# A change to a kernel

A Trainium2 kernel in Tile. Each change is traced through the code before it is run; then its result is given, and at the end why.

## The inputs

From the reference program:

~~~python
D_MODEL = 2048
BATCH = 1
SEQ = 256
DEPTH = 1
HEAD_DIM = 128
N_HEADS = D_MODEL // HEAD_DIM
N_HEADS_SB = N_HEADS // 2
N_HEADS_DIL = N_HEADS - N_HEADS_SB
D_SB = N_HEADS_SB * HEAD_DIM
D_DIL = N_HEADS_DIL * HEAD_DIM
QKV_WIDTH = 3 * (D_SB + D_DIL)
DILATED_BRANCHES = ((128, 1), (512, 4), (2048, 16))
QUERY_BLOCK = 128
D_FF = 5504
CONV_WIDTH = 3
ROPE_THETA = 10000.0
RMS_EPS = 1e-6
kernel_name = 'hybrid_stickbreaking_dilated_convffn_layer'
_drawn_inputs = setup_inputs
def setup_inputs(seed: int = 0) -> dict:
    key = jax.random.key(seed)
    ks = jax.random.split(key, 16)
    f32 = jnp.float32
    def gain(k, n):
        return 1.0 + 0.05 * jax.random.normal(k, (DEPTH, n), f32)
    return {
        'x': jax.random.normal(ks[0], (BATCH, SEQ, D_MODEL), f32),
        'pre_mix_gain': gain(ks[1], D_MODEL),
        'post_mix_gain': gain(ks[2], D_MODEL),
        'pre_ffn_gain': gain(ks[3], D_MODEL),
        'post_ffn_gain': gain(ks[4], D_MODEL),
        'w_in': jax.random.normal(ks[5], (DEPTH, D_MODEL, QKV_WIDTH), f32) * D_MODEL ** -0.5,
        'sb_out_gain': gain(ks[6], D_SB),
        'dil_out_gain': gain(ks[7], D_DIL),
        'w_out': jax.random.normal(ks[8], (DEPTH, D_SB + D_DIL, D_MODEL), f32) * (D_SB + D_DIL) ** -0.5,
        'w_up': jax.random.normal(ks[9], (DEPTH, D_MODEL, 2 * D_FF), f32) * D_MODEL ** -0.5,
        'conv_w': jax.random.normal(ks[10], (DEPTH, CONV_WIDTH, 2 * D_FF), f32) * CONV_WIDTH ** -0.5,
        'conv_b': 0.02 * jax.random.normal(ks[11], (DEPTH, 2 * D_FF), f32),
        'w_down': jax.random.normal(ks[12], (DEPTH, D_FF, D_MODEL), f32) * D_FF ** -0.5,
    }
def setup_inputs(seed=0):
    import zlib
    import numpy as np
    out = dict(_drawn_inputs(seed))
    spreads = {}
    factors = {'conv_b': 3.435}
    for name, (base, spread) in spreads.items():
        noise = np.random.default_rng([zlib.crc32(name.encode()), seed]).standard_normal(out[name].shape)
        drawn = base * np.exp(spread * noise) if base else spread * noise
        out[name] = __import__('jax').numpy.asarray(drawn.astype(out[name].dtype))
    for name, factor in factors.items():
        out[name] = (out[name] * factor).astype(out[name].dtype)
    return out
~~~

## The kernel

This version passes the check below.

~~~python
from contextlib import ExitStack
import numpy as np
import concourse.bass as bass
import concourse.tile as tile
from concourse import mybir
from concourse._compat import with_exitstack
F32 = mybir.dt.float32
F32R = mybir.dt.float32r
BF16 = mybir.dt.bfloat16
AF = mybir.ActivationFunctionType
ALU = mybir.AluOpType
PSUM = bass.MemoryType.PSUM
P = 128
D = 2048
S = 256
KT = D // P
NH = 16
DFF = 5504
FT = DFF // P
EPS = 1e-6
RAW_BUFS = 5
SCALE = 128.0 ** -0.5
NEG = -1e30
C_ID, C_TRI, C_LNC, C_COS, C_SIN, C_MSK, C_END = 0, 128, 256, 640, 896, 1152, 1280
P_PRE, P_HEAD, P_FFN, P_CW, P_CB, P_END = 0, 16, 32, 48, 48 + 258, 48 + 258 + 86
@with_exitstack
def layer_kernel(ctx: ExitStack, tc: tile.TileContext, a, out: bass.AP):
    nc = tc.nc
    V, A, T, G = nc.vector, nc.scalar, nc.tensor, nc.gpsimd
    cpool = ctx.enter_context(tc.tile_pool(name="cpool", bufs=1))
    wpool = ctx.enter_context(tc.tile_pool(name="wpool", bufs=3))
    small = ctx.enter_context(tc.tile_pool(name="small", bufs=4))
    ps_mm = ctx.enter_context(tc.tile_pool(name="ps_mm", bufs=4, space=PSUM))
    ps_at = ctx.enter_context(tc.tile_pool(name="ps_at", bufs=4, space=PSUM))
    HALF = 1024
    def load(src, w):
        raws = []
        for lo in range(0, w, HALF):
            n = min(HALF, w - lo)
            raw = wpool.tile([P, n], F32, tag="raw", name="raw", bufs=RAW_BUFS, padded_shape=[P, HALF])
            nc.sync.dma_start(raw, src[:, lo:lo + n])
            raws.append(raw)
        return raws
    def split(raws):
        parts = []
        for raw in raws:
            n = raw.shape[1]
            wh = wpool.tile([P, n], F32R, tag="wh", name="wh", bufs=4, padded_shape=[P, HALF])
            wl = wpool.tile([P, n], F32R, tag="wl", name="wl", bufs=4, padded_shape=[P, HALF])
            A.copy(wh, raw)
            V.tensor_tensor(wl, raw, wh.bitcast(F32), op=ALU.subtract)
            parts.append((wh, wl))
        return parts
    def mm_stationary(ps, parts, hi, lo):
        for i, (wh, wl) in enumerate(parts):
            for j in range(8):
                k = 8 * i + j
                ws = wh[:, j * P:(j + 1) * P]
                T.matmul(ps, ws, hi[:, k, :], start=(k == 0), stop=False)
                T.matmul(ps, ws, lo[:, k, :], start=False, stop=False)
            for j in range(8):
                k = 8 * i + j
                T.matmul(ps, wl[:, j * P:(j + 1) * P], hi[:, k, :], start=False, stop=(k == KT - 1))
    def mm_moving(ps, parts, hi, lo, k0, first, last):
        for i, (wh, wl) in enumerate(parts):
            n = wh.shape[1] // 512
            for t in range(2):
                ts = slice(t * P, (t + 1) * P)
                for j in range(n):
                    k = k0 + 2 * i + j
                    ws = wh[:, j * 512:(j + 1) * 512]
                    T.matmul(ps[t], hi[:, k, ts], ws, start=(first and i == 0 and j == 0), stop=False)
                    T.matmul(ps[t], lo[:, k, ts], ws, start=False, stop=False)
                for j in range(n):
                    k = k0 + 2 * i + j
                    T.matmul(ps[t], hi[:, k, ts], wl[:, j * 512:(j + 1) * 512], start=False,
                             stop=(last and i == len(parts) - 1 and j == n - 1))
    def rstd_of(v, n):
        l = small.tile([P, n], F32, tag=f"rl{n}", name="rl")
        A.activation(l, v, AF.Ln)
        r0 = small.tile([P, n], F32, tag=f"r0{n}", name="r0")
        A.activation(r0, l, AF.Exp, scale=-0.5)
        q = small.tile([P, n], F32, tag=f"rq{n}", name="rq")
        V.tensor_tensor(q, r0, r0, op=ALU.mult)
        V.tensor_tensor(q, q, v, op=ALU.mult)
        V.tensor_scalar(q, q, -0.5, 1.5, op0=ALU.mult, op1=ALU.add)
        r = small.tile([P, n], F32, tag=f"rr{n}", name="rr")
        V.tensor_tensor(r, r0, q, op=ALU.mult)
        return r
    chunks = []
    for g in range(4):
        for kq in range(4):
            chunks.append(("v", g, kq, a["w_v"][g, kq], 2048))
        for h in range(4 * g, 4 * g + 4):
            for s in range(2):
                chunks.append(("qk", h, s, a["w_qk"][h, s], 2048))
    for c0, c1 in ((0, 1), (2, 3)):
        for c, kqs in ((c0, (0, 1, 2)), (c1, (0, 1, 2)), (c0, (3,)), (c1, (3,))) if c0 == 0 else ((2, (0, 1, 2, 3)), (3, (0, 1, 2, 3))):
            for kq in kqs:
                chunks.append(("out", c, kq, a["w_o"][c, kq], 2048))
    for j in range(FT):
        for s in range(2):
            chunks.append(("up", j, s, a["w_up"][j, s], 2048))
    NDK = (FT + 3) // 4
    for c in range(4):
        for kq in range(NDK):
            n = min(4, FT - 4 * kq)
            chunks.append(("down", c, kq, a["w_dn"][c, :, kq * 2048:kq * 2048 + n * 512], n * 512))
    raws, parts_of = {}, {}
    LOADS, SPLITS = 2, 1
    def ahead(i):
        while len(raws) < min(len(chunks), i + 1 + LOADS):
            j = len(raws)
            raws[j] = load(chunks[j][3], chunks[j][4])
        while len(parts_of) < min(len(chunks), i + 1 + SPLITS):
            j = len(parts_of)
            parts_of[j] = split(raws[j])
        return parts_of[i]
    par = cpool.tile([P, P_END], F32, name="par")
    A.dma_start(par, a["par"])
    cst = cpool.tile([P, C_END], F32, name="cst")
    x1 = cpool.tile([P, 2, D], F32, name="x1")
    hT = [cpool.tile([P, KT, S], F32R, tag=f"hT{i}", name=f"hT{i}") for i in range(2)]
    ident = cst[:, C_ID:C_ID + P]
    phA = tc.tile_pool(name="phA", bufs=2)
    apool = phA.__enter__()
    mix = [apool.tile([P, NH, S], F32R, name=f"mix{i}", bufs=1) for i in range(2)]
    mg = apool.tile([P, 2, D], F32, name="mg", bufs=1)
    gbc = apool.tile([P, D], F32, name="gbc", bufs=1)
    raws[0] = None
    for p4 in range(4):
        xt = wpool.tile([P, 4, S], F32, tag="raw", name="xt", bufs=RAW_BUFS)
        nc.sync.dma_start(xt, a["xT"][:, p4 * 4 * S:(p4 + 1) * 4 * S].rearrange("p (k s) -> p k s", k=4))
        if p4 == 0:
            raws[0] = load(chunks[0][3], chunks[0][4])
        for j in range(4):
            k = 4 * p4 + j
            gp = par[:, P_PRE + k:P_PRE + k + 1]
            A.activation(hT[0][:, k, :], xt[:, j, :], AF.Copy, scale=gp)
            V.scalar_tensor_tensor(hT[1][:, k, :], xt[:, j, :], gp, hT[0][:, k, :].bitcast(F32), op0=ALU.mult, op1=ALU.subtract)
    A.dma_start(cst, a["cst"])
    A.dma_start(x1, a["x"].rearrange("(t p) d -> p t d", p=P))
    negones = cpool.tile([P, P], F32, name="negones")
    G.memset(negones, -1.0)
    ones = cpool.tile([P, P], F32, name="ones")
    G.memset(ones, 1.0)
    idb = cpool.tile([P, P], BF16, name="idb")
    mskb = cpool.tile([P, P], BF16, name="mskb")
    G.tensor_copy(idb, ident)
    G.tensor_copy(mskb, cst[:, C_MSK:C_MSK + P])
    ss = small.tile([P, 2], F32, tag="ssx", name="ssx", bufs=1)
    for t in range(2):
        A.activation(mg[:, t, :], x1[:, t, :], AF.Square, accum_out=ss[:, t:t + 1])
    v0 = small.tile([P, 2], F32, tag="vx", name="vx", bufs=1)
    V.tensor_scalar(v0, ss, 1.0 / D, EPS, op0=ALU.mult, op1=ALU.add)
    r0_ = rstd_of(v0, 2)
    rstd1 = cpool.tile([P, 2], F32, name="rstd1")
    V.tensor_copy(rstd1, r0_)
    def along_rows(r, name):
        ps = ps_at.tile([P, S], F32, tag="at", name=name)
        for t in range(2):
            dg = small.tile([P, P], F32, tag="diag", name="diag", bufs=1)
            V.tensor_scalar(dg, ident, r[:, t:t + 1], None, op0=ALU.mult)
            T.matmul(ps[:, t * P:(t + 1) * P], ones, dg, start=True, stop=True)
        return ps
    rB = apool.tile([P, 2, S], F32, name="rB", bufs=1)
    rps = along_rows(rstd1, "rps")
    V.tensor_scalar(rB[:, 0, :], rps, SCALE, None, op0=ALU.mult)
    V.tensor_copy(rB[:, 1, :], rps)
    cosR = apool.tile([P, 2, S], F32, name="cosR", bufs=1)
    sinR = apool.tile([P, 2, S], F32, name="sinR", bufs=1)
    for s in range(2):
        V.tensor_tensor(cosR[:, s, :], cst[:, C_COS:C_COS + S], rB[:, s, :], op=ALU.mult)
        V.tensor_tensor(sinR[:, s, :], cst[:, C_SIN:C_SIN + S], rB[:, s, :], op=ALU.mult)
    vts = {}
    def finish_head(h, at, den):
        vt = vts[h // 4]
        hc = slice((h % 4) * P, (h % 4 + 1) * P)
        po = ps_at.tile([P, 2, P], F32, tag="at", name="po")
        T.matmul(po[:, 0, :], at[:, 0:P], vt[:, 0, hc], start=True, stop=True)
        T.matmul(po[:, 1, :], at[:, P:2 * P], vt[:, 0, hc], start=True, stop=False)
        T.matmul(po[:, 1, :], at[:, 2 * P:3 * P], vt[:, 1, hc], start=False, stop=True)
        hs = small.tile([P, 2], F32, tag="hs", name="hs")
        for t in range(2):
            jk = apool.tile([P, P], F32, tag="jk", name="jk")
            A.activation(jk, po[:, t, :], AF.Square, accum_out=hs[:, t:t + 1])
        v = small.tile([P, 2], F32, tag="hv", name="hv")
        if den is None:
            V.tensor_scalar(v, hs, 1.0 / P, EPS, op0=ALU.mult, op1=ALU.add)
        else:
            e2 = small.tile([P, 2], F32, tag="e2", name="e2")
            V.scalar_tensor_tensor(e2, den, EPS, den, op0=ALU.mult, op1=ALU.mult)
            V.scalar_tensor_tensor(v, hs, 1.0 / P, e2, op0=ALU.mult, op1=ALU.add)
        r = rstd_of(v, 2)
        on = apool.tile([P, 2, P], F32, tag="on", name="on")
        for t in range(2):
            V.tensor_scalar(on[:, t, :], po[:, t, :], r[:, t:t + 1], None, op0=ALU.mult)
        yield
        pt = ps_at.tile([P, S], F32, tag="at", name="pt")
        for t in range(2):
            T.transpose(pt[:, t * P:(t + 1) * P], on[:, t, :], ident)
        gp = par[:, P_HEAD + h:P_HEAD + h + 1]
        A.activation(mix[0][:, h, :], pt, AF.Copy, scale=gp)
        V.scalar_tensor_tensor(mix[1][:, h, :], pt, gp, mix[0][:, h, :].bitcast(F32), op0=ALU.mult, op1=ALU.subtract)
    def stick_head(h, ps):
        qk = apool.tile([P, 2, S], F32, tag="qk", name="qk", bufs=3)
        V.tensor_tensor(qk, ps, rB, op=ALU.mult)
        yield
        z = ps_at.tile([P, 3 * P], F32, tag="at", name="z")
        T.matmul(z[:, 0:S], qk[:, 1, 0:P], qk[:, 0, :], start=True, stop=False, skip_group_check=True)
        T.matmul(z[:, S:3 * P], qk[:, 1, P:S], qk[:, 0, P:S], start=False, stop=False, skip_group_check=True)
        T.matmul(z[:, 0:P], idb, mskb, start=False, stop=False, skip_group_check=True)
        T.matmul(z[:, S:3 * P], idb, mskb, start=False, stop=True, skip_group_check=True)
        e = apool.tile([P, 3 * P], F32, tag="t15", name="e", bufs=3)
        A.activation(e, z, AF.Abs)
        A.activation(e, e, AF.Exp, scale=-1.0)
        A.activation(e, e, AF.Ln, bias=1.0)
        sp = apool.tile([P, 3 * P], F32, tag="t15", name="sp", bufs=3)
        V.scalar_tensor_tensor(sp, z, 0.0, e, op0=ALU.max, op1=ALU.add)
        yield
        T.matmul(z, cst[:, C_TRI:C_TRI + P], sp, start=False, stop=False, skip_group_check=True)
        T.matmul(z[:, P:S], negones, sp[:, S:3 * P], start=False, stop=True, skip_group_check=True)
        at = apool.tile([P, 3 * P], F32, tag="atw", name="atw", bufs=3)
        A.activation(at, z, AF.Exp)
        yield
        yield from finish_head(h, at, None)
    def dilated_head(h, ps):
        rot = apool.tile([P, 2, S], F32, tag="t2", name="rot", bufs=3)
        A.copy(rot[0:64], ps[64:128])
        A.copy(rot[64:128], ps[0:64])
        qk = apool.tile([P, 2, S], F32, tag="qk", name="qk", bufs=3)
        V.tensor_tensor(qk, ps, cosR, op=ALU.mult)
        V.tensor_tensor(rot, rot, sinR, op=ALU.mult)
        V.tensor_tensor(qk, qk, rot, op=ALU.add)
        yield
        z = ps_at.tile([P, 3 * P], F32, tag="at", name="z")
        T.matmul(z[:, 0:P], qk[:, 0, 0:P], qk[:, 1, 0:P], start=True, stop=True)
        T.matmul(z[:, P:3 * P], qk[:, 0, P:S], qk[:, 1, :], start=True, stop=True)
        sm = apool.tile([P, 3 * P], F32, tag="t15", name="sm", bufs=3)
        m = small.tile([P, 2], F32, tag="m", name="m")
        den = small.tile([P, 2], F32, tag="den", name="den")
        for t, cs in ((0, slice(0, P)), (1, slice(P, 3 * P))):
            V.tensor_tensor_reduce(sm[:, cs], z[:, cs], cst[:, C_LNC + cs.start:C_LNC + cs.stop], scale=1.0, scalar=NEG,
                                   op0=ALU.add, op1=ALU.max, accum_out=m[:, t:t + 1])
        V.tensor_scalar(m, m, -1.0, None, op0=ALU.mult)
        for t, cs in ((0, slice(0, P)), (1, slice(P, 3 * P))):
            A.activation(sm[:, cs], sm[:, cs], AF.Exp, bias=m[:, t:t + 1], accum_out=den[:, t:t + 1])
        yield
        pt = ps_at.tile([P, 3 * P], F32, tag="at", name="ptw")
        for i in range(3):
            T.transpose(pt[:, i * P:(i + 1) * P], sm[:, i * P:(i + 1) * P], ident)
        at = apool.tile([P, 3 * P], F32, tag="atw", name="atw", bufs=3)
        A.copy(at, pt)
        yield
        yield from finish_head(h, at, den)
    class Rows:
        def __init__(self, dst, name):
            self.dst = dst
            self.ss = small.tile([P, 2, 4], F32, tag="ss" + name, name="ss" + name, bufs=1)
        def take(self, ps, t, c):
            cs = slice(c * 512, (c + 1) * 512)
            V.tensor_tensor(self.dst[:, t, cs], ps, gbc[:, cs], op=ALU.mult)
            jk = wpool.tile([P, 512], BF16, tag="jks", name="jks", bufs=1)
            A.activation(jk, ps, AF.Square, accum_out=self.ss[:, t, c:c + 1])
        def rstd(self):
            v = small.tile([P, 2], F32, tag="rv", name="rv")
            for t in range(2):
                jk = small.tile([P, 4], F32, tag="rj", name="rj")
                V.tensor_scalar(jk, self.ss[:, t, :], 1.0 / D, EPS, op0=ALU.mult, op1=ALU.add, accum_out=v[:, t:t + 1])
            return rstd_of(v, 2)
    active = []
    def step():
        for gen in list(active):
            if next(gen, "end") == "end":
                active.remove(gen)
    mm = {}
    rows = None
    up_u = {}
    r2B = None
    yt = None
    phB = None
    conv = None
    for i, (kind, p, s, _, w) in enumerate(chunks):
        parts = ahead(i)
        if kind == "v":
            if s == 0:
                mm["v"] = [ps_mm.tile([P, 512], F32, tag="mm", name="mmv") for _ in range(2)]
            mm_moving(mm["v"], parts, hT[0], hT[1], 4 * s, s == 0, s == 3)
            if s == 3:
                vts[p] = apool.tile([P, 2, 512], F32, tag="vt", name="vt")
                for t in range(2):
                    A.activation(vts[p][:, t, :], mm["v"][t], AF.Copy, scale=rstd1[:, t:t + 1])
        elif kind == "qk":
            if s == 0:
                mm["qk"] = ps_mm.tile([P, 2, S], F32, tag="mm", name="mmqk")
            mm_stationary(mm["qk"][:, s, :], parts, hT[0], hT[1])
            if s == 1:
                active.append(stick_head(p, mm["qk"]) if p < 8 else dilated_head(p, mm["qk"]))
        elif kind == "out":
            if s == 0:
                mm["out", p] = [ps_mm.tile([P, 512], F32, tag="mm", name="mmo") for _ in range(2)]
                if rows is None:
                    nc.sync.dma_start(gbc, a["gpost"][0:1, :].partition_broadcast(P))
                    rows = Rows(mg, "o")
            mm_moving(mm["out", p], parts, mix[0], mix[1], 4 * s, s == 0, s == 3)
            if s == 3:
                for t in range(2):
                    rows.take(mm["out", p][t], t, p)
            if p == 3 and s == 3:
                r = rows.rstd()
                for c in range(4):
                    cs = slice(c * 512, (c + 1) * 512)
                    for t in range(2):
                        V.scalar_tensor_tensor(x1[:, t, cs], mg[:, t, cs], r[:, t:t + 1], x1[:, t, cs], op0=ALU.mult, op1=ALU.add)
                    for b in range(2):
                        pt = ps_at.tile([P, 2, S], F32, tag="at", name="pth")
                        for j in range(2):
                            k = 4 * c + 2 * b + j
                            for t in range(2):
                                T.transpose(pt[:, j, t * P:(t + 1) * P], x1[:, t, k * P:(k + 1) * P], ident)
                        for j in range(2):
                            k = 4 * c + 2 * b + j
                            gp = par[:, P_FFN + k:P_FFN + k + 1]
                            A.activation(hT[0][:, k, :], pt[:, j, :], AF.Copy, scale=gp)
                            V.scalar_tensor_tensor(hT[1][:, k, :], pt[:, j, :], gp, hT[0][:, k, :].bitcast(F32),
                                                   op0=ALU.mult, op1=ALU.subtract)
                ss2 = small.tile([P, 2], F32, tag="ssx", name="ss2", bufs=1)
                for t in range(2):
                    A.activation(mg[:, t, :], x1[:, t, :], AF.Square, accum_out=ss2[:, t:t + 1])
                v2 = small.tile([P, 2], F32, tag="vx", name="v2", bufs=1)
                V.tensor_scalar(v2, ss2, 1.0 / D, EPS, op0=ALU.mult, op1=ALU.add)
                r2 = rstd_of(v2, 2)
                r2B = cpool.tile([P, S], F32, name="r2B")
                V.tensor_copy(r2B, along_rows(r2, "r2ps"))
                phA.__exit__(None, None, None)
                phB = ctx.enter_context(tc.tile_pool(name="phB", bufs=2))
                yt = [phB.tile([P, FT, S], F32R, name=f"yt{i}", bufs=1) for i in range(2)]
        elif kind == "up":
            ps = ps_mm.tile([P, S], F32, tag="mm", name="mmu")
            mm_stationary(ps, parts, hT[0], hT[1])
            f = FT * s + p
            cw = lambda n: par[:, P_CW + 3 * f + n:P_CW + 3 * f + n + 1]
            u = phB.tile([P, S], F32, tag="u", name="u")
            V.tensor_tensor(u, ps, r2B, op=ALU.mult)
            cv = phB.tile([P, S], F32, tag=f"cv{s}", name="cv")
            A.activation(cv, u, AF.Identity, scale=cw(2), bias=par[:, P_CB + f:P_CB + f + 1])
            V.scalar_tensor_tensor(cv[:, 1:], u[:, :S - 1], cw(1), cv[:, 1:], op0=ALU.mult, op1=ALU.add)
            V.scalar_tensor_tensor(cv[:, 2:], u[:, :S - 2], cw(0), cv[:, 2:], op0=ALU.mult, op1=ALU.add)
            if s == 0:
                A.activation(cv, cv, AF.Gelu_apprx_tanh)
                conv = cv
            else:
                V.tensor_tensor(cv, conv, cv, op=ALU.mult)
                A.copy(yt[0][:, p, :], cv)
                V.tensor_tensor(yt[1][:, p, :], cv, yt[0][:, p, :].bitcast(F32), op=ALU.subtract)
        else:
            if s == 0:
                mm["dn"] = [ps_mm.tile([P, 512], F32, tag="mm", name="mmd") for _ in range(2)]
                if p == 0:
                    gbc = cpool.tile([P, D], F32, tag="hT1", name="gbc2", padded_shape=[P, KT * S])
                    nc.sync.dma_start(gbc, a["gpost"][1:2, :].partition_broadcast(P))
                    fg = cpool.tile([P, 2, D], F32, tag="hT0", name="fg")
                    rows = Rows(fg, "d")
            mm_moving(mm["dn"], parts, yt[0], yt[1], 4 * s, s == 0, s == NDK - 1)
            if s == NDK - 1:
                for t in range(2):
                    rows.take(mm["dn"][t], t, p)
                if p == 3:
                    r = rows.rstd()
                    for c in range(4):
                        cs = slice(c * 512, (c + 1) * 512)
                        for t in range(2):
                            V.scalar_tensor_tensor(fg[:, t, cs], fg[:, t, cs], r[:, t:t + 1], x1[:, t, cs], op0=ALU.mult, op1=ALU.add)
                            nc.sync.dma_start(out[t * P:(t + 1) * P, cs], fg[:, t, cs])
        step()
def _constants():
    f32 = np.float32
    c = np.zeros((P, C_END), f32)
    i = np.arange(P)
    c[:, C_ID:C_ID + P] = np.eye(P, dtype=f32)
    c[:, C_TRI:C_TRI + P] = np.where(i[:, None] >= i[None, :], f32(-1), f32(0))
    q, k = np.arange(S)[:, None], np.arange(S)[None, :]
    d = q - k
    n = np.zeros((S, S), np.int64)
    for window, dil in ((128, 1), (512, 4), (2048, 16)):
        n += (d >= 0) & (d % dil == 0) & (d // dil <= window // dil)
    ln = np.where(n > 0, np.log(np.maximum(n, 1)), NEG).astype(f32)
    c[:, C_LNC:C_LNC + P] = ln[:P, :P]
    c[:, C_LNC + P:C_LNC + 3 * P] = ln[P:, :]
    inv = f32(10000.0) ** (-np.arange(0, P, 2, dtype=f32) / f32(P))
    ang = np.arange(S, dtype=f32)[None, :] * inv[:, None].astype(f32)
    c[:, C_COS:C_COS + S] = np.concatenate([np.cos(ang), np.cos(ang)], 0)
    c[:, C_SIN:C_SIN + S] = np.concatenate([-np.sin(ang), np.sin(ang)], 0)
    c[:, C_MSK:C_MSK + P] = np.where(i[:, None] >= i[None, :], f32(NEG), f32(0))
    return c
def _laid_out(inp):
    x = np.asarray(inp["x"])[0]
    w_in = np.asarray(inp["w_in"])[0]
    blk = w_in.reshape(KT, P, 48, P).transpose(2, 1, 0, 3)
    q = np.concatenate([blk[0:8], blk[24:32]], 0)
    k = np.concatenate([blk[8:16], blk[32:40]], 0)
    wv = w_in.reshape(4, 4, P, 12, 512).transpose(3, 0, 2, 1, 4)
    cols = lambda v, n: np.asarray(v).reshape(n, P).T
    heads = np.concatenate([np.asarray(inp["sb_out_gain"])[0], np.asarray(inp["dil_out_gain"])[0]])
    par = np.concatenate([
        cols(inp["pre_mix_gain"], KT), cols(heads, NH), cols(inp["pre_ffn_gain"], KT),
        np.asarray(inp["conv_w"])[0].reshape(3, 2 * FT, P).transpose(2, 1, 0).reshape(P, 6 * FT),
        cols(inp["conv_b"], 2 * FT)], 1)
    arrays = {
        "x": x,
        "xT": x.T.reshape(KT, P, S).transpose(1, 0, 2).reshape(P, KT * S),
        "w_qk": np.stack([q, k], 1).reshape(NH, 2, P, 2048),
        "w_v": np.concatenate([wv[4:6], wv[10:12]], 0).reshape(4, 4, P, 2048),
        "w_o": np.asarray(inp["w_out"])[0].reshape(4, 4, P, 4, 512).transpose(3, 0, 2, 1, 4).reshape(4, 4, P, 2048),
        "w_up": np.asarray(inp["w_up"])[0].reshape(KT, P, 2, FT, P).transpose(3, 2, 1, 0, 4).reshape(FT, 2, P, 2048),
        "w_dn": np.asarray(inp["w_down"])[0].reshape(FT, P, 4, 512).transpose(2, 1, 0, 3).reshape(4, P, FT * 512),
        "par": par,
        "gpost": np.concatenate([np.asarray(inp["post_mix_gain"]), np.asarray(inp["post_ffn_gain"])], 0),
        "cst": _constants(),
    }
    return {n: np.ascontiguousarray(v) for n, v in arrays.items()}
def kernel(**inputs):
    import concourse.bacc as bacc
    from concourse.bass_utils import run_bass_kernel_spmd
    nc = bacc.Bacc("TRN2", target_bir_lowering=False, num_devices=1)
    arrays = _laid_out(inputs)
    aps = {n: nc.dram_tensor(f"in_{n}", v.shape, F32, kind="ExternalInput").ap() for n, v in arrays.items()}
    out = nc.dram_tensor("out_0", (S, D), F32, kind="ExternalOutput").ap()
    with tile.TileContext(nc) as tc:
        layer_kernel(tc, aps, out)
    r = run_bass_kernel_spmd(nc, [{f"in_{n}": v for n, v in arrays.items()}], core_ids=[0])
    return np.asarray(r.results[0]["out_0"]).reshape(1, S, D)
~~~

## The check

Each version is built for the chip and then run in the instruction-level simulator with its race detector on. The run must end, and the outputs must be finite and agree with the reference within bounds. A version can fail by a data race, a semaphore race, a deadlock, NaN or inf, wrong values, a read of memory that it has not written, or a refusal by the build. The simulator fills memory that was never written with NaN and refuses most reads of bytes that still belong to an earlier tile. Tile gives a tile its slot at its first write; tiles of one tag take their slots in the order in which the code first writes them, while other ready work may be reordered; a deadlock over slots is found when the kernel is built.

## Change 1, to the kernel above

~~~diff
--- before.py
+++ after.py
@@ -33,10 +33,10 @@
     ps_mm = ctx.enter_context(tc.tile_pool(name="ps_mm", bufs=4, space=PSUM))
     ps_at = ctx.enter_context(tc.tile_pool(name="ps_at", bufs=4, space=PSUM))
     HALF = 1024
-    def load(src, w):
+    def load(src, w, piece=HALF):
         raws = []
-        for lo in range(0, w, HALF):
-            n = min(HALF, w - lo)
+        for lo in range(0, w, piece):
+            n = min(piece, w - lo)
             raw = wpool.tile([P, n], F32, tag="raw", name="raw", bufs=RAW_BUFS, padded_shape=[P, HALF])
             nc.sync.dma_start(raw, src[:, lo:lo + n])
             raws.append(raw)
@@ -62,19 +62,21 @@
                 k = 8 * i + j
                 T.matmul(ps, wl[:, j * P:(j + 1) * P], hi[:, k, :], start=False, stop=(k == KT - 1))
     def mm_moving(ps, parts, hi, lo, k0, first, last):
+        k1 = k0
         for i, (wh, wl) in enumerate(parts):
             n = wh.shape[1] // 512
             for t in range(2):
                 ts = slice(t * P, (t + 1) * P)
                 for j in range(n):
-                    k = k0 + 2 * i + j
+                    k = k1 + j
                     ws = wh[:, j * 512:(j + 1) * 512]
                     T.matmul(ps[t], hi[:, k, ts], ws, start=(first and i == 0 and j == 0), stop=False)
                     T.matmul(ps[t], lo[:, k, ts], ws, start=False, stop=False)
                 for j in range(n):
-                    k = k0 + 2 * i + j
+                    k = k1 + j
                     T.matmul(ps[t], hi[:, k, ts], wl[:, j * 512:(j + 1) * 512], start=False,
                              stop=(last and i == len(parts) - 1 and j == n - 1))
+            k1 += n
     def rstd_of(v, n):
         l = small.tile([P, n], F32, tag=f"rl{n}", name="rl")
         A.activation(l, v, AF.Ln)
@@ -106,18 +108,21 @@
         for kq in range(NDK):
             n = min(4, FT - 4 * kq)
             chunks.append(("down", c, kq, a["w_dn"][c, :, kq * 2048:kq * 2048 + n * 512], n * 512))
-    raws, parts_of = {}, {}
+    raws, parts_of, between = {}, {}, {}
     LOADS, SPLITS = 2, 1
     def ahead(i):
         while len(raws) < min(len(chunks), i + 1 + LOADS):
             j = len(raws)
+            if j in between:
+                nc.sync.dma_start(*between[j])
             raws[j] = load(chunks[j][3], chunks[j][4])
         while len(parts_of) < min(len(chunks), i + 1 + SPLITS):
             j = len(parts_of)
             parts_of[j] = split(raws[j])
         return parts_of[i]
+    A.preload_act_table_set("natural_log_exp_and_others")
+    gpre = cpool.tile([P, KT], F32, name="gpre")
     par = cpool.tile([P, P_END], F32, name="par")
-    A.dma_start(par, a["par"])
     cst = cpool.tile([P, C_END], F32, name="cst")
     x1 = cpool.tile([P, 2, D], F32, name="x1")
     hT = [cpool.tile([P, KT, S], F32R, tag=f"hT{i}", name=f"hT{i}") for i in range(2)]
@@ -127,35 +132,42 @@
     mix = [apool.tile([P, NH, S], F32R, name=f"mix{i}", bufs=1) for i in range(2)]
     mg = apool.tile([P, 2, D], F32, name="mg", bufs=1)
     gbc = apool.tile([P, D], F32, name="gbc", bufs=1)
-    raws[0] = None
-    for p4 in range(4):
-        xt = wpool.tile([P, 4, S], F32, tag="raw", name="xt", bufs=RAW_BUFS)
-        nc.sync.dma_start(xt, a["xT"][:, p4 * 4 * S:(p4 + 1) * 4 * S].rearrange("p (k s) -> p k s", k=4))
-        if p4 == 0:
-            raws[0] = load(chunks[0][3], chunks[0][4])
-        for j in range(4):
-            k = 4 * p4 + j
-            gp = par[:, P_PRE + k:P_PRE + k + 1]
-            A.activation(hT[0][:, k, :], xt[:, j, :], AF.Copy, scale=gp)
-            V.scalar_tensor_tensor(hT[1][:, k, :], xt[:, j, :], gp, hT[0][:, k, :].bitcast(F32), op0=ALU.mult, op1=ALU.subtract)
-    A.dma_start(cst, a["cst"])
-    A.dma_start(x1, a["x"].rearrange("(t p) d -> p t d", p=P))
+    xt = mg.rearrange("p t d -> p (t d)").rearrange("p (k s) -> p k s", k=KT)
+    def load_x(lo, hi):
+        nc.sync.dma_start(xt[:, lo:hi, :], a["xT"][:, lo * S:hi * S].rearrange("p (k s) -> p k s", k=hi - lo))
+    def split_x(lo, hi):
+        for k in range(lo, hi):
+            gp = gpre[:, k:k + 1]
+            A.activation(hT[0][:, k, :], xt[:, k, :], AF.Copy, scale=gp)
+            V.scalar_tensor_tensor(hT[1][:, k, :], xt[:, k, :], gp, hT[0][:, k, :].bitcast(F32), op0=ALU.mult, op1=ALU.subtract)
+    raws[0], parts_of[0] = [], []
+    for k in range(4):
+        raws[0] += load(chunks[0][3][:, k * 512:(k + 1) * 512], 512)
+        load_x(k, k + 1)
+        if k == 0:
+            nc.sync.dma_start(gpre, a["par"][:, P_PRE:P_PRE + KT])
+        split_x(k, k + 1)
+        parts_of[0] += split(raws[0][k:k + 1])
+    for i in range(1, 4):
+        load_x(4 * i, 4 * i + 4)
+        raws[i] = load(chunks[i][3], chunks[i][4])
+        split_x(4 * i, 4 * i + 4)
+        if i == 1:
+            parts_of[1] = split(raws[1])
+    between[4] = (x1[:, 0, :], a["x"][0:P, :])
+    between[5] = (x1[:, 1, :], a["x"][P:S, :])
+    between[6] = (cst, a["cst"])
+    between[7] = (par, a["par"])
     negones = cpool.tile([P, P], F32, name="negones")
     G.memset(negones, -1.0)
     ones = cpool.tile([P, P], F32, name="ones")
     G.memset(ones, 1.0)
     idb = cpool.tile([P, P], BF16, name="idb")
     mskb = cpool.tile([P, P], BF16, name="mskb")
-    G.tensor_copy(idb, ident)
-    G.tensor_copy(mskb, cst[:, C_MSK:C_MSK + P])
-    ss = small.tile([P, 2], F32, tag="ssx", name="ssx", bufs=1)
-    for t in range(2):
-        A.activation(mg[:, t, :], x1[:, t, :], AF.Square, accum_out=ss[:, t:t + 1])
-    v0 = small.tile([P, 2], F32, tag="vx", name="vx", bufs=1)
-    V.tensor_scalar(v0, ss, 1.0 / D, EPS, op0=ALU.mult, op1=ALU.add)
-    r0_ = rstd_of(v0, 2)
+    rB = apool.tile([P, 2, S], F32, name="rB", bufs=1)
+    cosR = apool.tile([P, 2, S], F32, name="cosR", bufs=1)
+    sinR = apool.tile([P, 2, S], F32, name="sinR", bufs=1)
     rstd1 = cpool.tile([P, 2], F32, name="rstd1")
-    V.tensor_copy(rstd1, r0_)
     def along_rows(r, name):
         ps = ps_at.tile([P, S], F32, tag="at", name=name)
         for t in range(2):
@@ -163,15 +175,21 @@
             V.tensor_scalar(dg, ident, r[:, t:t + 1], None, op0=ALU.mult)
             T.matmul(ps[:, t * P:(t + 1) * P], ones, dg, start=True, stop=True)
         return ps
-    rB = apool.tile([P, 2, S], F32, name="rB", bufs=1)
-    rps = along_rows(rstd1, "rps")
-    V.tensor_scalar(rB[:, 0, :], rps, SCALE, None, op0=ALU.mult)
-    V.tensor_copy(rB[:, 1, :], rps)
-    cosR = apool.tile([P, 2, S], F32, name="cosR", bufs=1)
-    sinR = apool.tile([P, 2, S], F32, name="sinR", bufs=1)
-    for s in range(2):
-        V.tensor_tensor(cosR[:, s, :], cst[:, C_COS:C_COS + S], rB[:, s, :], op=ALU.mult)
-        V.tensor_tensor(sinR[:, s, :], cst[:, C_SIN:C_SIN + S], rB[:, s, :], op=ALU.mult)
+    def first_norm():
+        G.tensor_copy(idb, ident)
+        G.tensor_copy(mskb, cst[:, C_MSK:C_MSK + P])
+        ss = small.tile([P, 2], F32, tag="ssx", name="ssx", bufs=1)
+        for t in range(2):
+            A.activation(gbc, x1[:, t, :], AF.Square, accum_out=ss[:, t:t + 1])
+        v0 = small.tile([P, 2], F32, tag="vx", name="vx", bufs=1)
+        V.tensor_scalar(v0, ss, 1.0 / D, EPS, op0=ALU.mult, op1=ALU.add)
+        V.tensor_copy(rstd1, rstd_of(v0, 2))
+        rps = along_rows(rstd1, "rps")
+        V.tensor_scalar(rB[:, 0, :], rps, SCALE, None, op0=ALU.mult)
+        V.tensor_copy(rB[:, 1, :], rps)
+        for s in range(2):
+            V.tensor_tensor(cosR[:, s, :], cst[:, C_COS:C_COS + S], rB[:, s, :], op=ALU.mult)
+            V.tensor_tensor(sinR[:, s, :], cst[:, C_SIN:C_SIN + S], rB[:, s, :], op=ALU.mult)
     vts = {}
     def finish_head(h, at, den):
         vt = vts[h // 4]
@@ -280,6 +298,8 @@
     yt = None
     phB = None
     conv = None
+    late = None
+    LATE = 3
     for i, (kind, p, s, _, w) in enumerate(chunks):
         parts = ahead(i)
         if kind == "v":
@@ -287,9 +307,20 @@
                 mm["v"] = [ps_mm.tile([P, 512], F32, tag="mm", name="mmv") for _ in range(2)]
             mm_moving(mm["v"], parts, hT[0], hT[1], 4 * s, s == 0, s == 3)
             if s == 3:
-                vts[p] = apool.tile([P, 2, 512], F32, tag="vt", name="vt")
+                late = LATE if p == 0 else 0
+        if kind in ("v", "qk") and late is not None:
+            if late == 0:
+                g = p // 4 if kind == "qk" else p
+                if g == 0:
+                    first_norm()
+                vts[g] = apool.tile([P, 2, 512], F32, tag="vt", name="vt")
                 for t in range(2):
-                    A.activation(vts[p][:, t, :], mm["v"][t], AF.Copy, scale=rstd1[:, t:t + 1])
+                    A.activation(vts[g][:, t, :], mm["v"][t], AF.Copy, scale=rstd1[:, t:t + 1])
+                late = None
+            else:
+                late -= 1
+        if kind == "v":
+            pass
         elif kind == "qk":
             if s == 0:
                 mm["qk"] = ps_mm.tile([P, 2, S], F32, tag="mm", name="mmqk")
~~~

### Trace

1. The hunks, in order.
 - `load` gains `piece`; tag "raw" and its padded shape stay.
 - `mm_moving` counts k with `k1`, adding n per part.
 - `between` places DMAs on the sync queue inside `ahead`.
 - `preload_act_table_set`, tile `gpre` [P,16], and the early `par` load removed.
 - xT now lands in `mg` (viewed as `xt`). Chunk 0 is loaded in four 512-wide pieces, and chunks 1 to 3 are loaded before the loop.
 - x1, cst and par become between[4..7].
 - The norm block moves into `first_norm()`, with `gbc` as scratch.
 - The loop gains `late`, `LATE = 3`, and a delayed `vts` copy.

2. `mm_moving`. With chunk 0, parts are four tiles of 512, so n = 1 and k1 runs 0, 1, 2, 3. With chunk 1, two parts of 1024 give n = 2 and k = 4, 5, 6, 7. The last "down" chunk has FT = 43, kq = 10, n·512 = 1536: parts of 1024 and 512, k = 40, 41, 42. The `start` flag falls on i = 0, j = 0 and `stop` on the last part. The indices agree with the old formula wherever parts were 1024 wide.

3. Do the "raw" slots (5) and "wh"/"wl" slots (4 each) close a cycle? Chunk 0 takes raw 1 to 4, each split right after its load, and uses all four wh slots. Chunk 1 takes raw 5 and 6; raw 6 needs only the split of piece 0. `split(raws[1])` at i = 1 needs wh slots that the loop's chunk 0 matmuls release. Those matmuls need `parts_of[0]` and hT k = 0 to 3, all traced ahead of that split. So the chunk 1 copy waits for TensorE, and TensorE waits for nothing behind that copy. Chunks 2 and 3 need four raw slots: the splits of pieces 1 to 3 free three, and the fourth comes free when chunk 1's first half is split. No cycle.

4. First writes of `gpre`, `xt` and `hT`. The `gpre` DMA sits between `load_x(0, 1)` and `split_x(0, 1)`, so it precedes its first reader. `load_x` writes k = 0, 1, 2, 3, then 4 to 7, 8 to 11, 12 to 15, each before its `split_x`. `mg` is next written by `Rows.take`, long afterwards, and Tile tracks that overlap on the same tile.

5. When do the between DMAs go out? Before the loop len(raws) = 4. `ahead(0)` and `ahead(1)` ask for 3 and 4, so nothing loads. `ahead(2)` loads j = 4 (x1 half 0), `ahead(3)` j = 5 (x1 half 1), `ahead(4)` j = 6 (cst), `ahead(5)` j = 7 (par). `first_norm` needs x1 and cst, so from trip 5 on they are written in trace order. `par` is first read in the tail of `finish_head`, so that also closes.

6. The `late` counter, by hand. Chunk order is v 0..3 at i = 0..3, then head 0 at i = 4 (s = 0) and i = 5 (s = 1), then head 1 at i = 6, 7.
 - i = 3: `late = LATE if p == 0 else 0` gives 3. The next test is met in the same trip, and `late -= 1` gives 2.
 - i = 4: 2 becomes 1.
 - i = 5: 1 becomes 0 through the else branch; `first_norm()` is not called.
 - i = 6: `late == 0`, g = 0, so `first_norm()` and the `vts[0]` copy are traced here.

7. Who reads `rB` first? At i = 5, s == 1, so `active.append(stick_head(p, mm["qk"]))` runs, and the same trip ends in `step()`. `next(gen)` executes the generator up to its first yield: `V.tensor_tensor(qk, ps, rB, op=ALU.mult)`. That is in trip 5. The only writers of `rB` are `V.tensor_scalar(rB[:, 0, :], rps, ...)` and `V.tensor_copy(rB[:, 1, :], rps)` inside `first_norm`, traced in trip 6.

8. Could anything reorder the write ahead of the read? Dependencies follow the trace: a read with no earlier write gets no read-after-write edge, and the later write becomes a write-after-read on it. `rB` was previously written before the loop; now its declaration before the loop writes nothing, since a slot comes with the first write. Nothing else in the code writes `rB` or fills it by memset. Head 0's `qk` therefore multiplies by bytes no instruction has written, on every schedule. Had the pending count reached 0 one trip earlier, `first_norm` would precede the append in trip 5; with 3 it does not.

9. The remaining reads of the moved block. `stick_head(0)`'s second segment runs at i = 6, after `first_norm`, so `idb` and `mskb` are written by then. `finish_head(0)` begins at i = 8, so `vts[0]` exists. For p = 1 to 3 `late = 0`, and the copy happens in the same trip using `rstd1`, already written. `cosR` and `sinR` are first read by head 8. Only the head 0 read of `rB` is early.

10. `gbc` as Square output: [P, 2048] F32 into a [P, 2048] slice, then overwritten by the gpost DMA before `take`; ordered on one tile. `G.tensor_copy(idb, ident)` moves SBUF to SBUF, so the GpSimd ban on PSUM in the Trainium skill's PSUM page is not touched.

11. `A.preload_act_table_set("natural_log_exp_and_others")` names a set that the Trainium skill's ScalarE page lists with both exp and ln. Its builder method is not printed; the verdict does not rest on it. New space is 64 bytes a partition for `gpre`.

12. Weighing. Chunk indices, slots and late DMAs hold. One fault is certain on any schedule: the multiply in trip 5 reads `rB` before its first write in trip 6. Had the simulator let the read through, NaN would follow into head 0, but the refusal of an unwritten read comes first. The forecast is a failure by a read of memory never written.

Verdict before the run: it reads memory that it has not written, or goes out of bounds (chance of passing: 3 in 100).

### Result

The version read memory that it had not written, or went out of bounds.

~~~text
RuntimeError: Attempt to read data for sbuf tensor rB_174 (id: 42) accessed memory that's uninitialized
~~~

## Trying a fix

Step 7 found this fault: `rB_174` in the message is the `rB` tile that head 0's multiply reads in trip 5, while `first_norm()` writes it in trip 6. The repair is to trace `first_norm()` by trip 5; shortening the count keeps most of the delay the change wanted.

~~~diff
--- before.py
+++ after.py
@@ -300,5 +300,5 @@
     conv = None
     late = None
-    LATE = 3
+    LATE = 2
     for i, (kind, p, s, _, w) in enumerate(chunks):
         parts = ahead(i)
~~~

With 2, trips 3 and 4 bring the count to 1 and 0, and trip 5 traces `first_norm()` before `active.append` and `step()`. `x1` and `cst` are loaded by `ahead(4)`, so its inputs exist. The norm's matmuls now precede chunk 5's, but wait only on loads and work traced earlier. PSUM slots suffice and no SBUF is added. The remaining risk is a later fault that the early stop hid. Chance of passing: 93 in 100.

The patched version passed the check.

The run confirms that `LATE = 2` is enough for the check; the patched version was not run on a chip. The patch cures the fault, because the writes of `rB` are now traced before head 0's read. It gives up one trip of the delay of the norm and of the `vts[0]` copy, and keeps the rest of the change. Tracing `first_norm()` in trip 5 ahead of the append, apart from the `vts[0]` copy, would also mend it.

## Why change 1 failed

The rule comes from the code and the message: a tile's writer must be traced before its reader, since a read with no earlier write has nothing to wait for. Before the change, the norm block stood ahead of the loop, so `rB` was written before any head was appended.

A chip would be harmed too, by the code: head 0's q and k would be multiplied by whatever bytes lie in that SBUF range (not run).

The trace in hindsight. The forecast was right, for the real cause. Steps 6 to 8 decided it, and they hold.

Step 11 left the unprinted `preload_act_table_set` open. The patched version keeps that call and passed, so build and simulator accept it.

To carry over. When a setup block is delayed by a trip counter inside a software-pipelined loop, count the exact trip in which it is traced. Compare that with the first generator segment that reads its tiles, including segments run by a `step()` in the trip that appends them.
